# A change to a kernel

A Trainium2 kernel in raw Bass. Each change is traced through the code before it is run; then its result is given, and at the end why.

## The inputs

From the reference program:

~~~python
D_MODEL = 1024
BATCH = 1
SEQ = 512
DEPTH = 1
DEC_BATCH = 1
DEC_SEQ = 1024
PAST_LEN = 128
H_RET = 8
DK_RET = 64
DV_RET = 64
RET_CHUNK = 128
H_MLA = 4
MLA_Q_RANK = 256
MLA_KV_RANK = 128
MLA_NOPE = 128
MLA_ROPE = 64
MLA_V = 128
Q_BLOCK = 128
ROPE_BASE = 10000.0
D_MIX = H_RET * DV_RET + H_MLA * MLA_V
D_IN = 2 * H_RET * DK_RET + 2 * H_RET * DV_RET + MLA_Q_RANK + MLA_KV_RANK + MLA_ROPE
N_GROUPS = 4
EXPERTS_PER_GROUP = 8
N_EXPERTS = N_GROUPS * EXPERTS_PER_GROUP
TOP_K = 2
D_EXPERT = 512
MOE_BLOCK = 128
EPS = 1e-6
kernel_name = 'hymba_retnet_mla_hmoe_encoder'
_drawn_inputs = setup_inputs
def setup_inputs(seed: int = 0) -> dict:
    key = jax.random.key(seed)
    ks = jax.random.split(key, 20)
    f32 = jnp.float32
    nrm = lambda k, shape, scale: jax.random.normal(k, shape, f32) * scale
    base_decay = -(5.0 + jnp.arange(H_RET, dtype=f32)) * math.log(2.0)
    return {
        'x_prompt': nrm(ks[0], (BATCH, SEQ, D_MODEL), 1.0),
        'x_sample': nrm(ks[1], (DEC_BATCH, DEC_SEQ, D_MODEL), 1.0),
        'g_mix': 1.0 + nrm(ks[2], (DEPTH, D_MODEL), 0.01),
        'w_in': nrm(ks[3], (DEPTH, D_MODEL, D_IN), D_MODEL ** -0.5),
        'ret_log_decay': base_decay[None, None, :] + nrm(ks[4], (DEPTH, 2, H_RET), 0.1),
        'ret_gn_g': 1.0 + nrm(ks[5], (DEPTH, H_RET * DV_RET), 0.01),
        'mla_q_norm_g': 1.0 + nrm(ks[6], (DEPTH, MLA_Q_RANK), 0.01),
        'w_q_up': nrm(ks[7], (DEPTH, MLA_Q_RANK, H_MLA * (MLA_NOPE + MLA_ROPE)), MLA_Q_RANK ** -0.5),
        'mla_kv_norm_g': 1.0 + nrm(ks[8], (DEPTH, MLA_KV_RANK), 0.01),
        'w_kv_up': nrm(ks[9], (DEPTH, MLA_KV_RANK, H_MLA * (MLA_NOPE + MLA_V)), MLA_KV_RANK ** -0.5),
        'w_out': nrm(ks[10], (DEPTH, D_MIX, D_MODEL), D_MIX ** -0.5),
        'g_ffn': 1.0 + nrm(ks[11], (DEPTH, D_MODEL), 0.01),
        'w_router_group': nrm(ks[12], (DEPTH, D_MODEL, N_GROUPS), D_MODEL ** -0.5),
        'w_router_expert': nrm(ks[13], (DEPTH, D_MODEL, N_EXPERTS), D_MODEL ** -0.5),
        'w_exp_gate': nrm(ks[14], (DEPTH, N_EXPERTS, D_MODEL, D_EXPERT), D_MODEL ** -0.5),
        'w_exp_up': nrm(ks[15], (DEPTH, N_EXPERTS, D_MODEL, D_EXPERT), D_MODEL ** -0.5),
        'w_exp_down': nrm(ks[16], (DEPTH, N_EXPERTS, D_EXPERT, D_MODEL), D_EXPERT ** -0.5),
        'g_final': 1.0 + nrm(ks[17], (D_MODEL,), 0.01),
    }
def setup_inputs(seed=0):
    import zlib
    import numpy as np
    out = dict(_drawn_inputs(seed))
    spreads = {}
    factors = {'g_mix': 3.03,
     'ret_gn_g': 5.763,
     'mla_q_norm_g': 8.0,
     'mla_kv_norm_g': 7.256,
     'g_ffn': 3.097,
     'g_final': 5.744}
    for name, (base, spread) in spreads.items():
        noise = np.random.default_rng([zlib.crc32(name.encode()), seed]).standard_normal(out[name].shape)
        drawn = base * np.exp(spread * noise) if base else spread * noise
        out[name] = __import__('jax').numpy.asarray(drawn.astype(out[name].dtype))
    for name, factor in factors.items():
        out[name] = (out[name] * factor).astype(out[name].dtype)
    return out
~~~

## The kernel

This version passes the check below. Parts that the changes do not touch are left out, as marked.

~~~python
from contextlib import ExitStack
import numpy as np
import concourse.bass as bass
from concourse import mybir
F32 = mybir.dt.float32
F32R = mybir.dt.float32r
BF16 = mybir.dt.bfloat16
I32 = mybir.dt.int32
U32 = mybir.dt.uint32
ALU = mybir.AluOpType
ACT = mybir.ActivationFunctionType
AX = mybir.AxisListType
P = 128
D = 1024
KD = D // P
SEQS = ((0, 4), (4, 8))
TILES = 12
TOK = TILES * P
HR, DR = 8, 64
RW = HR * DR
HM, NOPE, ROPE, VD = 4, 128, 64, 128
# ... lines 22 to 28 left out
class Steps:
    def __init__(self, eng, sem, per):
        self.eng, self.sem, self.per, self.base, self.n = eng, sem, per, 0, 0
    def begin(self, i):
        self.base, self.n = i * self.per, 0
    def end(self):
        assert self.n == self.per, (self.n, self.per)
    def done(self, ins):
        ins.then_inc(self.sem, 1)
        self.n += 1
    def settle(self):
        self.eng.wait_ge(self.sem, self.base + self.n)
    def chain(self, ins):
        self.done(ins)
        self.settle()
# ... lines 44 to 53 left out
def three_passes(pe, out, st_hi, st_lo, mv_hi, mv_lo, first, last):
    pe.matmul(out, st_hi, mv_hi, start=first, stop=False)
    pe.matmul(out, st_hi, mv_lo, start=False, stop=False)
    return pe.matmul(out, st_lo, mv_hi, start=False, stop=last)
# ... lines 58 to 64 left out
def phase_sem(nc, sems, name):
    sems.append(nc.alloc_semaphore(name))
    return sems[-1]
def phase_project(nc, x_all, w_in, g_mix, g_q, g_kv, rope, ident_d, log_decay, gn_g, dist_d, index_d, span_d, mid, mixT, w_cat, absorb, shared):
    with ExitStack() as ctx:
        def sb(name, shape, dt=F32):
            return ctx.enter_context(nc.sbuf_tensor("a_" + name, shape, dt))
# ... lines 72 to 97 left out
        index, rate, wk = sb("index", [P, 4]), sb("rate", [P, 2, HR]), sb("wk", [P, 2, HR])
# ... lines 99 to 115 left out
        bank = [ctx.enter_context(nc.psum_tensor(f"a_p{i}", [P, 512], F32)) for i in range(8)]
# ... lines 117 to 138 left out
        s_ps, s_sc, s_o, s_osq, s_var, s_ort, s_rs, s_nrm = (
# ... lines 140 to 149 left out
        for first, tiles in SEQS:
# ... lines 151 to 161 left out
        def _(sp):
# ... lines 163 to 168 left out
            def load_w(m):
                k, cols, _, _, raw = piece(m)
                if m >= NST:
                    sp.wait_ge(s_wlo, m - NST + 1)
                sp.dma_start(raw, w_v[:, k, cols]).then_inc(s_raw[m % NST], 16)
# ... lines 174 to 177 left out
            def load_kv(t):
# ... lines 179 to 181 left out
                else:
                    sp.wait_ge(s_o, t - 1)
# ... lines 184 to 197 left out
            sp.dma_start(index[:], index_d).then_inc(s_tabs, 16)
# ... lines 199 to 213 left out
            for t in range(N):
                if t == 4:
                    sp.wait_ge(s_o, 3)
# ... lines 217 to 228 left out
        def _(pool):
            nc.gpsimd.memset(eps[:], EPS).then_inc(s_eps, 1)
            w_v = w_in.rearrange("(p k) n -> p k n", k=KD)
            for m in range(2 * KD, 5 * KD):
                k, cols, _, _, raw = piece(m)
                pool.wait_ge(s_wlo, m - NST + 1)
                pool.dma_start(raw, w_v[:, k, cols]).then_inc(s_raw2[m % NST], 16)
# ... lines 236 to 257 left out
        def _(pe):
# ... lines 259 to 291 left out
            def scores(t, odd):
# ... lines 293 to 302 left out
                for pair in range(HR // 2):
                    cols = slice(pair * P, (pair + 1) * P)
# ... lines 305 to 307 left out
            def outputs(t):
# ... lines 309 to 321 left out
                ins.then_inc(s_o, 1)
# ... lines 323 to 412 left out
        def _(act):
# ... lines 414 to 498 left out
            def square_out(t):
                act.wait_ge(s_o, t + 1)
# ... lines 501 to 572 left out
        def _(dve):
            def lo_of_x(n):
                for b in range(2):
                    cols = slice(b * 512, (b + 1) * 512)
# ... lines 577 to 588 left out
            def center(t):
# ... lines 590 to 593 left out
                nc.vector.tensor_reduce(vm[:], v3, AX.X, ALU.add).then_inc(s_vm, 1)
                dve.wait_ge(s_vm, t + 1)
                nc.vector.scalar_tensor_tensor(out=v3, in0=vm[:].unsqueeze(2).broadcast_to([P, HR, DR]),
                                               scalar=-1.0 / DR, in1=v3, op0=ALU.mult, op1=ALU.add).then_inc(s_vc, 1)
# ... lines 598 to 632 left out
            def scan(t, part):
# ... lines 634 to 636 left out
                for i in due:
# ... lines 638 to 640 left out
                    if t == N - 1:
                        dve.wait_ge(s_qrot, part + 1)
# ... lines 643 to 650 left out
                    nc.vector.tensor_tensor(st[b][rows], st[b][rows], tmp, ALU.add).then_inc(s_scan, 1)
            def key_weights():
                dve.wait_ge(s_exps, 1)
                nc.vector.tensor_scalar(wk[:], wk[:], float(DR) ** -0.5, None, ALU.mult).then_inc(s_wk, 1)
            def decays():
                for h in range(HR):
# ... lines 657 to 660 left out
                    nc.vector.scalar_tensor_tensor(out=dmat[:, h % 2, h // 2, :], in0=dist[:, 1],
                                                   scalar=rate[:, 1, h:h + 1], in1=dtmp, op0=ALU.mult,
                                                   op1=ALU.add).then_inc(s_lin, 1)
                dve.wait_ge(s_dm, HR)
                nc.vector.tensor_scalar(dmat[:], dmat[:], float(DR) ** -0.5, None, ALU.mult).then_inc(s_wk, 1)
# ... lines 666 to 675 left out
            def decayed(t, odd):
                dve.wait_ge(s_ps, 2 * t + odd + 1)
                dve.wait_ge(s_wk, 2)
                if t:
                    dve.wait_ge(s_o, t)
# ... lines 681 to 684 left out
            def weigh_queries(t, r):
                dve.wait_ge(s_qd, 2 * t + r + 1)
                if t:
                    dve.wait_ge(s_o, t)
# ... lines 689 to 692 left out
            def latent(t):
# ... lines 694 to 715 left out
                nc.vector.tensor_tensor(both, kr1[:].unsqueeze(1).broadcast_to([P, 2, DR]),
                                        kr2[:].unsqueeze(1).broadcast_to([P, 2, DR]), ALU.add).then_inc(s_ctok, 1)
            def spread(t):
# ... lines 719 to 721 left out
                nc.vector.tensor_reduce(var[:], o_sb.rearrange("p (h d) -> p h d", h=HR), AX.X,
                                        ALU.add).then_inc(s_var, 1)
# ... lines 724 to 745 left out
            for first, tiles in SEQS:
                nc.vector.memset(st[first][0:DR], 0.0)
                nc.vector.memset(st[first + tiles - 1][DR:P], 0.0).then_inc(s_zero, 1)
# ... lines 749 to 795 left out
def out_piece(shared, table, k, c):
    first = table[k][c] * 512
    return shared[:, first:first + 512]
def phase_latent(nc, mid, w_cat, w_out, rope, ident_d, mixT, absorb, shared):
    SCALE = float(NOPE + ROPE) ** -0.5
    with ExitStack() as ctx:
        def sb(name, shape, dt=F32):
            return ctx.enter_context(nc.sbuf_tensor("c_" + name, shape, dt))
# ... lines 804 to 813 left out
        v_hi, v_lo = sb("v_hi", [P, TILES, P], F32R), sb("v_lo", [P, TILES, P], F32R)
# ... lines 815 to 817 left out
        pT3_hi, pT3_lo = sb("pT_hi", [P, 8, 512], F32R), sb("pT_lo", [P, 8, 512], F32R)
# ... lines 819 to 829 left out
        pt = ctx.enter_context(nc.psum_tensor("c_pt", [P, 1024], F32))
        po = ctx.enter_context(nc.psum_tensor("c_po", [P, 512], F32))
# ... lines 832 to 840 left out
        s_q, s_qhi, s_qlo = sem("q"), sem("qhi"), sem("qlo")
# ... lines 842 to 845 left out
        s_pt, s_phi, s_plo = sem("pt"), sem("phi"), sem("plo")
        s_o, s_oev, s_ost = sem("o"), sem("oev"), [sem("ost0"), sem("ost1")]
        groups = [(0, h, 0) for h in range(HM)] + [(1, h, b) for h in range(HM) for b in (1, 2)]
        NG_ = len(groups)
        units = [(s, h, b, j) for s, h, b in groups for j in range(4)]
        NU = len(units)
        halves = [SEQS[s][1] // 4 for s, _, _, _ in units]
        done = [sum(halves[:u]) for u in range(NU + 1)]
# ... lines 854 to 873 left out
        def _(sp):
# ... lines 875 to 878 left out
            def load_out(i):
# ... lines 880 to 884 left out
                first = RW + i * P if i < HM else (i - HM) * P
                sp.dma_start(o_raw[i % 2], w_out[first:first + P, :]).then_inc(s_oraw[i % 2], 16)
            def keep_out(g):
                _, h, b = groups[g]
                sp.wait_ge(s_oev, g + 1)
# ... lines 890 to 920 left out
            sp.wait_ge(s_ost[0], 16 * NG_ // 2)
            sp.wait_ge(s_ost[1], 16 * NG_ // 2)
        @block.gpsimd
        def _(pool):
            for t in range(TILES):
                pool.wait_ge(s_chi, t + 1)
                cols = slice(t * P, (t + 1) * P)
# ... lines 928 to 935 left out
        def _(pe):
# ... lines 937 to 950 left out
            def queries(g):
# ... lines 952 to 958 left out
                cols = slice(b * 512, (b + 1) * 512)
# ... lines 960 to 963 left out
                ins.then_inc(s_q, 1)
            def rotary(n):
# ... lines 966 to 975 left out
                for j in range(2):
                    for k in range(2):
                        cols = slice((2 * n + j) * P, (2 * n + j + 1) * P)
# ... lines 979 to 999 left out
            def fold(h, c):
# ... lines 1001 to 1008 left out
                cols = slice(c * 512, (c + 1) * 512)
                three_passes(pe, pz[:], w_hi[:, rows], w_lo[:, rows], w_hi[:, cols], w_lo[:, cols],
                             True, True).then_inc(s_f, 1)
            def scores(u):
                s, h, b, j = units[u]
                g = u // 4
                first, tiles = SEQS[s]
# ... lines 1016 to 1019 left out
                pe.wait_ge(s_clo, first + tiles)
# ... lines 1021 to 1030 left out
            def transposes(u, part):
                pe.wait_ge(s_pn, u + 1)
                for i, c in list(enumerate(banks(u)))[part]:
                    if bank_free(u, i):
                        pe.wait_ge(s_plo, bank_free(u, i))
# ... lines 1036 to 1041 left out
            def weigh(g, part):
                s, h, b = groups[g]
                first, tiles = SEQS[s]
                pe.wait_ge(s_plo, done[4 * g + 4])
                if g:
                    pe.wait_ge(s_oev, g)
                else:
                    pe.wait_ge(s_turn, 1)
                pe.wait_ge(s_vlo, 1 if s == 0 else 3)
                for k in range(4 * part, 4 * part + 4):
# ... lines 1052 to 1057 stand in the diff
                elif u in (3, 5, 7, 9):
                    turn((u + 1) // 2)
                elif u in (4, 6):
                    rotary(u // 2 + 2)
# ... lines 1062 to 1075 left out
            for h in range(HM):
                for k in range(2):
                    c0, n0 = (2 * h + k) * P, W_QN + h * 256 + k * P
                    keys = slice(W_KT + h * P, W_KT + (h + 1) * P)
                    ins = three_passes(pe, pt[:, c0:c0 + P], w_hi[:, n0:n0 + P], w_lo[:, n0:n0 + P],
# ... lines 1081 to 1096 left out
            for u in range(NU):
                if u + 2 < NU:
# ... lines 1099 to 1101 left out
                if u >= 4 and u % 4 == 0:
                    weigh(u // 4 - 1, 0)
                transposes(u, slice(0, 1))
                if u > 4 * HM and u % 4 == 0:
                    aside(u + 1)
# ... lines 1107 to 1114 stand in the diff
                act.wait_ge(s_ct[t % 3], 16 * (t // 3 + 1))
                cols = slice(t * P, (t + 1) * P)
                x3 = stage[t % 3].rearrange("p (k i) -> p k i", k=4)
                nc.scalar.copy(cq_hi[:, :, cols], x3[:, 0:2, :])
                nc.scalar.copy(key_hi[:, :, cols], x3[:, 2:4, :]).then_inc(s_chi, 1)
# ... lines 1120 to 1123 left out
            def take_values(b):
                act.wait_ge(s_v, 2 * b + 1)
                nc.scalar.copy(v_hi[:, 4 * b:4 * b + 4, :].rearrange("p t d -> p (t d)"),
                               v_bank(2 * b)[:]).then_inc(s_vhi, 1)
            def take_queries(g):
                act.wait_ge(s_q, g + 1)
# ... lines 1130 to 1149 left out
            def split_mix(k):
                act.wait_ge(s_oraw[k % 2], 16 * (k // 2 + 3))
                act.wait_ge(s_q, 11 if k == 0 else 12)
                if k >= 2:
                    act.wait_ge(s_f, 8)
                for c in range(2):
                    ins = nc.scalar.copy(out_piece(shared, OUT_HI, k, c), o_raw[k % 2][:, c * 512:(c + 1) * 512])
                ins.then_inc(s_ohi, 1)
# ... lines 1158 to 1172 left out
            def take_hi(u, part):
                g, j = u // 4, u % 4
                for i, c in list(enumerate(banks(u)))[part]:
                    act.wait_ge(s_pt, done[u] + i + 1)
                    if g:
                        act.wait_ge(s_o, weighed[g] - (1 if g > HM and i == 0 else 0))
# ... lines 1179 to 1181 left out
            def take_out(g):
                act.wait_ge(s_o, weighed[g + 1])
                if g >= 2:
                    act.wait_ge(s_ost[g % 2], 16 * (g // 2))
                nc.scalar.copy(oT[:, g % 2, :], po[:]).then_inc(s_oev, 1)
            def prepare(u):
# ... lines 1188 to 1205 left out
                    take_turned(5)
                elif u in (10, 11):
                    take_queries(u - 6)
                elif u in (12, 14):
# ... lines 1210 to 1217 stand in the diff
                elif u % 4 == 1 and 21 <= u <= 41:
                    take_fold((u - 17) // 8, (u - 17) // 4 % 2)
                elif u == 16:
                    take_fold(0, 0)
# ... lines 1222 to 1247 left out
            for u in range(NU):
                if u + 1 < NU:
# ... lines 1250 to 1252 left out
                take_hi(u, slice(0, 1))
                if u > 4 * HM and u % 4 == 0:
                    aside(u + 1)
                if u >= 4 and u % 4 == 0:
# ... lines 1257 to 1262 stand in the diff
            def take_m(c):
                cols = slice(c * 512, (c + 1) * 512)
                dve.wait_ge(s_mhi, c + 1)
                nc.vector.scalar_tensor_tensor(out=m_lo[:, cols], in0=pt[:, cols], scalar=SCALE,
                                               in1=m_hi[:, cols].bitcast(F32), op0=ALU.mult,
                                               op1=ALU.subtract).then_inc(s_mlo, 1)
            def take_values(b):
                dve.wait_ge(s_v, 2 * b + 2)
                nc.vector.tensor_copy(v_lo[:, 4 * b:4 * b + 4, :].rearrange("p t d -> p (t d)"),
# ... lines 1272 to 1276 left out
            def rotate(n):
# ... lines 1278 to 1294 left out
                nc.vector.tensor_tensor(rot[:, n % 2, :, :, DR:2 * DR], part1, part2, ALU.add).then_inc(s_rot, 1)
# ... lines 1296 to 1303 left out
            def split_mix(k):
                dve.wait_ge(s_ohi, HM + k + 1)
                for c in range(2):
                    ins = nc.vector.tensor_tensor(out_piece(shared, OUT_LO, k, c), o_raw[k % 2][:, c * 512:(c + 1) * 512],
                                                  out_piece(shared, OUT_HI, k, c).bitcast(F32), ALU.subtract)
                ins.then_inc(s_olo, 1)
# ... lines 1310 to 1318 left out
            def normalize(u):
# ... lines 1320 to 1324 left out
                if u >= 2:
                    dve.wait_ge(s_pt, done[u - 1])
                nc.vector.tensor_scalar(pn_sb[u % 2][:, 0:S], p_sb[u % 2][:, 0:S], share[:, one], None,
                                        ALU.mult).then_inc(s_pn, 1)
            def take_lo(u):
                j = u % 4
                for i, c in enumerate(banks(u)):
                    dve.wait_ge(s_phi, done[u] + i + 1)
                    nc.vector.tensor_tensor(pT3_lo[:, 4 * i:4 * i + 4, j * P:(j + 1) * P],
                                            pt[:, c * 512:(c + 1) * 512].rearrange("p (k i) -> p k i", k=4),
                                            pT3_hi[:, 4 * i:4 * i + 4, j * P:(j + 1) * P].bitcast(F32),
                                            ALU.subtract).then_inc(s_plo, 1)
            def prepare(u):
# ... lines 1338 to 1357 left out
                elif u % 4 == 0 and 20 <= u <= 40:
                    take_queries(u // 4 + 1)
                if u % 4 == 0 and 16 <= u <= 44:
# ... lines 1361 to 1368 stand in the diff
                                    ALU.subtract).then_inc(s_wlo, 1)
            dve.wait_ge(s_whi, 2)
            nc.vector.tensor_tensor(w_lo[:, W_VT:W_QR], w_raw[:, 0:512], w_hi[:, W_VT:W_QR].bitcast(F32),
# ... lines 1372 to 1388 left out
            for u in range(NU):
                normalize(u)
                if u:
                    take_lo(u - 1)
                if u + 2 < NU:
# ... lines 1394 to 1399 stand in the diff
MORE = 2 * ROWS // (P + 1)
AHEAD = 5
NBLK = NE + MORE + AHEAD
NEVER = 1.0e30
NOWHERE = 1 << 20
def raw_span(j):
    return slice(2048 * (j % 2), 2048 * (j % 2 + 1))
KB = 1024
SHARED_WORDS, SPLIT_WORDS, PLAIN_WORDS = 16384, 11264, 25536
class Map:
# ... lines 1410 to 1424 left out
    def add(self, shape, dt=F32):
# ... lines 1426 to 1431 left out
class Experts:
    def __init__(self, shared, split, plain, sem):
# ... lines 1434 to 1436 left out
        self.xT_hi, self.xT_lo = halves.add([P, D], F32R), halves.add([P, D], F32R)
        self.hT_hi, self.hT_lo = halves.add([P, FE], F32R), halves.add([P, FE], F32R)
# ... lines 1439 to 1443 left out
        sb = place.add
        self.ident = sb([P, P])
        self.g_row, self.eps = sb([P, D]), sb([P, 1])
        self.lists = sb([P, NE, 2], I32)
        self.late = [sb([P, 2], I32) for _ in range(2)]
        self.code = [sb([P, 1], I32) for _ in range(2)]
        self.gate = [sb([P, 1]) for _ in range(2)]
# ... lines 1451 to 1457 stand in the diff
        self.s_wlo = [sem(f"wlo{j}") for j in range(6)]
        self.s_gate, self.s_up, self.s_y = sem("gate"), sem("up"), sem("y")
        self.s_pairs, self.s_first = sem("pairs"), sem("first")
    def upper(self, eng, j, n):
        eng.wait_ge(self.s_raw[j], 16 * (n + 1))
        eng.wait_ge((self.s_gate, self.s_up, self.s_y)[j // 2], n)
        cols = raw_span(j)
        eng.copy(self.w_hi[j // 2][:, cols], self.raw[:, j // 2, cols]).then_inc(self.s_whi[j], 1)
    def lower(self, eng, j, n):
        eng.wait_ge(self.s_whi[j], n + 1)
        cols = raw_span(j)
        eng.tensor_tensor(self.w_lo[j // 2][:, cols], self.raw[:, j // 2, cols],
                          self.w_hi[j // 2][:, cols].bitcast(F32), ALU.subtract).then_inc(self.s_wlo[j], 1)
def phase_mix(nc, block, sems, shared, split, plain, acc, ex, mixT, x_all, g_ffn, w_rg, w_re, ident_d, route_d, blocks_d, x_mid,
              h_rows, table, s_tick, s_tock, w_exp):
    with ExitStack() as ctx:
        def sem(name):
            return phase_sem(nc, sems, "d_" + name)
        halves, place = Map(split, 0), Map(plain, ex.end)
        sb = place.add
        blocks, n_pairs, raw = ex.blocks, ex.n_pairs, ex.raw
# ... lines 1479 to 1482 left out
        empty = place.at([P, NE * ROWS // P * 2], I32, 56 * KB)
        upto = place.at([P, MORE + AHEAD, NE], F32, 64 * KB)
        uses = place.at([P, MORE + AHEAD, NE], F32, 68 * KB)
        ident, g_row = ex.ident, ex.g_row
        route = sb([P, 2 * NE + 2 * P])
        e_id, e_grp = route[:, 0:NE], route[:, NE:2 * NE]
        before, ones = route[:, 2 * NE:2 * NE + P], route[:, 2 * NE + P:]
# ... lines 1490 to 1497 left out
        hot = sb([P, 3, NE])
        seen = sb([P, NE])
        prod = sb([P, NE])
        place_, spot = sb([P, 2]), sb([P, 2])
        spot_i = sb([P, 2, 2], I32)
        entry = sb([P, 2, 2, 2], I32)
# ... lines 1504 to 1511 stand in the diff
        po = [acc[:, 1024 * i:1024 * (i + 1)] for i in range(2)]
        pt = acc[:, 2048:3072]
        pr, pp = acc[:, 3072:3584], acc[:, 3584:4096]
        s_const, s_init, s_zero = sem("const"), sem("init"), sem("zero")
        s_in, s_xr = ([sem(f"{n}{i}") for i in range(2)] for n in ("in", "xr"))
        s_mhi, s_mlo, s_po, s_x2, s_sq, s_root, s_rstd, s_h = (
            sem(n) for n in ("mhi", "mlo", "po", "x2", "sq", "root", "rstd", "h"))
        s_ht, s_htev, s_r, s_rev, s_hot, s_pp, s_spot = (sem(n) for n in ("ht", "htev", "r", "rev", "hot", "pp", "spot"))
        s_keep = [sem("keep0"), sem("keep1")]
        s_tab = [sem("tab0"), sem("tab1")]
        s_steps, s_wr, s_match, s_matched = sem("steps"), sem("wr"), sem("match"), sem("matched")
        s_d, s_q, s_odds, s_part, s_count = sem("d"), sem("q"), sem("odds"), sem("part"), sem("count")
        @block.sync
        def _(sp):
# ... lines 1526 to 1534 left out
            def tile(r, half, last):
                t = 2 * r + half
                if not last:
                    behind = not (isinstance(r, int) and r == 0 and half == 0)
# ... lines 1539 to 1546 left out
                if isinstance(r, int) and t == 1:
                    for j in range(6):
                        sp.dma_start(raw[:, j // 2, raw_span(j)],
                                     w_exp[j // 2][0][:, raw_span(j)]).then_inc(ex.s_raw[j], 16)
            pairs(sp, TILES, tile)
        @block.gpsimd
        def _(pool):
            nc.gpsimd.memset(eps[:], EPS).then_inc(s_init, 1)
            spare = empty[:].rearrange("p (m n a) -> p m n a", n=P, a=2)
            nc.gpsimd.iota(spare[:, :, :, 0], pattern=[[0, ROWS * NE // P // P], [1, P]], base=ROWS,
                           channel_multiplier=0)
            nc.gpsimd.iota(spare[:, :, :, 1], pattern=[[0, ROWS * NE // P // P], [0, P]], base=0,
# ... lines 1559 to 1565 stand in the diff
            nc.gpsimd.iota(step_no[:], pattern=[[1, MORE + AHEAD]], base=0, channel_multiplier=0,
                           allow_small_or_imprecise_dtypes=True).then_inc(s_init, 1)
            pool.wait_ge(s_zero, 1)
            pool.dma_start(table.rearrange("(p n) a -> p (n a)", p=P), empty[:]).then_inc(s_tab[1], 16)
            pool.wait_ge(s_tab[1], 16)
            def tile(r, half, last):
# ... lines 1572 to 1578 left out
                if not (isinstance(t, int) and t == 0):
# ... lines 1580 to 1601 left out
        def _(pe):
            def project(t, half):
                pe.wait_ge(s_mlo, t + 1)
                pe.wait_ge(s_x2, t - 1 if not isinstance(t, int) else max(0, t - 1))
                for b in range(2):
                    for k in range(KD):
                        rows = slice(k * P, (k + 1) * P)
                        ins = three_passes(pe, po[half][:, b * 512:(b + 1) * 512], mT_hi[:, half, rows],
# ... lines 1610 to 1613 left out
            pe.wait_ge(s_const, 112)
            def place_in_queue(t):
                pe.wait_ge(s_hot, t + 1)
                pe.matmul(pp[:, 0:NE], before, hot[:, 2, :], start=True, stop=False)
# ... lines 1618 to 1626 stand in the diff
                    project(t + 1, 1 - half)
                if not (isinstance(r, int) and r == 0):
                    match_places(t - 2)
                pe.wait_ge(s_x2, t + 1)
# ... lines 1631 to 1636 left out
                if not (isinstance(t, int) and t == 0):
# ... lines 1638 to 1640 left out
                if isinstance(t, int) and t == 0:
# ... lines 1642 to 1651 left out
            pe.wait_ge(ex.s_first, 1)
            pe.matmul(pp[:, 0:NE], ones, seen[:], start=True, stop=True).then_inc(s_count, 1)
        @block.scalar
        def _(act):
            def split(t, r, half):
                act.wait_ge(s_in[half], 16 * (r + 1))
                act.wait_ge(s_po, t - 1 if not isinstance(t, int) else max(0, t - 1))
# ... lines 1659 to 1667 left out
            def tile(r, half, last):
# ... lines 1669 to 1676 left out
                if not (isinstance(r, int) and r == TILES // 2 - 1):
# ... lines 1678 to 1681 left out
                nc.scalar.activation(part[:], odds[:], ACT.Exp).then_inc(s_part, 1)
            pairs(act, TILES, tile)
            act.wait_ge(s_po, TILES)
            for j in range(4):
                ex.upper(nc.scalar, j, 0)
        @block.vector
        def _(dve):
# ... lines 1689 to 1695 left out
                                    ALU.mult).then_inc(s_wr, 1)
            nc.vector.memset(g8[:], -NEVER)
            nc.vector.memset(seen[:], 0.0)
            dve.wait_ge(s_init, 3)
# ... lines 1700 to 1730 stand in the diff
                                                                 in1=share[:, 0:1], op0=ALU.add, op1=ALU.mult))
                dve.wait_ge(s_tab[half], 16 * t)
                if again:
                    nc.vector.tensor_scalar(entry[:, half, :, 0], entry[:, half, :, 0], float(2 * P), None, ALU.add)
                nc.vector.reciprocal(entry_share[:, half, 0, 1:2], share[:, 1:2])
                queue_steps.chain(nc.vector.tensor_copy(spot_i[:, half, :], spot[:]))
                nc.vector.tensor_tensor(entry_share[:, half, 1, 1:2], entry_share[:, half, 0, 1:2], part[:, NG:],
                                        ALU.mult)
                nc.vector.tensor_copy(pen[:, 0:1], spot[:, 0:1]).then_inc(s_spot, 1)
                queue_steps.end()
            def tile(r, half, last):
# ... lines 1742 to 1746 left out
                nc.vector.tensor_tensor(x2[:, half, :], po[half], xr[:, half, :], ALU.add).then_inc(s_x2, 1)
# ... lines 1748 to 1752 left out
                if not (isinstance(r, int) and r == TILES // 2 - 1):
# ... lines 1754 to 1759 left out
                steps.chain(nc.vector.max(g8max[:], g8[:]))
                settle_waits(dve, s_tock)
                steps.chain(nc.vector.max_index(g8i[:], g8max[:], g8[:]))
                steps.chain(nc.vector.tensor_copy(gf[:], g8i[:, 0:1]))
                steps.chain(nc.vector.tensor_scalar(mask[:], e_grp, gf[:, 0:1], None, ALU.is_equal))
# ... lines 1765 to 1767 left out
                steps.chain(nc.vector.tensor_scalar(pen[:], mask[:], 1.0, NEVER, ALU.subtract, ALU.mult))
                steps.chain(nc.vector.tensor_tensor(lem[:], lem[:], pen[:], ALU.add))
                settle_waits(dve, s_tock)
                steps.chain(nc.vector.max(e8[:], lem[:]))
                settle_waits(dve, s_tock)
                steps.chain(nc.vector.max_index(e8i[:], e8[:], lem[:]))
                steps.chain(nc.vector.tensor_copy(ef[:], e8i[:, 0:2]))
                for c in range(2):
                    ins = nc.vector.tensor_scalar(hot[:, c, :], e_id, ef[:, c:c + 1], None, ALU.is_equal)
                steps.chain(ins)
                nc.vector.tensor_tensor(hot[:, 2, :], hot[:, 0, :], hot[:, 1, :], ALU.add).then_inc(s_hot, 1)
                nc.vector.tensor_scalar(odds[:, 0:NG], g8[:, 0:NG], g8max[:, 0:1], None, ALU.subtract)
                nc.vector.tensor_tensor(odds[:, NG:], e8[:, 1:2], e8[:, 0:1], ALU.subtract).then_inc(s_odds, 1)
                steps.end()
            pairs(dve, TILES, tile)
            queue(TILES - 1, 1, True)
# ... lines 1784 to 1790 stand in the diff
            tail = Steps(dve, s_steps, 0)
            dve.wait_ge(s_count, 1)
            tail.chain(nc.vector.tensor_scalar(many_i[:], pp[:, 0:NE], 1.0, 1.0, ALU.max, ALU.subtract))
            tail.chain(nc.vector.tensor_scalar(many_i[:], many_i[:], 7, None, ALU.logical_shift_right))
            tail.chain(nc.vector.tensor_copy(many[:], many_i[:]))
            tail.chain(nc.vector.tensor_tensor_scan(incl[:], ones[:, 0:NE], many[:], 0.0, ALU.mult, ALU.add))
            shape = [P, MORE + AHEAD, NE]
            tail.chain(nc.vector.tensor_tensor(upto[:], incl[:].unsqueeze(1).broadcast_to(shape),
                                               step_no[:].unsqueeze(2).broadcast_to(shape), ALU.is_le))
            nc.vector.tensor_reduce(who[:], upto[:], AX.X, ALU.add)
            tail.chain(nc.vector.tensor_tensor(uses[:], upto[:], many[:].unsqueeze(1).broadcast_to(shape), ALU.mult))
            nc.vector.tensor_reduce(gone[:], uses[:], AX.X, ALU.add)
            tail.chain(nc.vector.tensor_scalar(who[:], who[:], float(NE - 1), None, ALU.min))
            tail.chain(nc.vector.tensor_tensor(base[:], step_no[:], gone[:], ALU.subtract))
            tail.chain(nc.vector.tensor_scalar(base[:], base[:], 1.0, float(P), ALU.add, ALU.mult))
            nc.vector.tensor_copy(blocks[:, 0, NE:], who[0:1, :])
            nc.vector.tensor_scalar(blocks[:, 1, NE:], base[0:1, :], float(ROWS - P), None, ALU.min)
            tail.chain(nc.vector.tensor_scalar(many_i[:, 0:1], incl[:, NE - 1:NE], float(NE + 1), None, ALU.add))
            tail.chain(nc.vector.tensor_scalar(many_i[:, 0:1], many_i[:, 0:1], 1, None, ALU.logical_shift_right))
            nc.vector.tensor_copy(n_pairs[:, 0:1], many_i[0:1, 0:1])
            nc.vector.tensor_scalar(n_pairs[:, 1:2], many_i[0:1, 0:1], -1.0, None, ALU.add).then_inc(ex.s_pairs, 1)
        return s_h, count_blocks, enter_last, entered
def phase_experts(nc, block, sems, split, plain, acc, ex, w_exp, h_rows, table, s_tick, x_mid, g_final, out, s_normed, count_blocks,
                  enter_last, entered):
    KF = FE // P
    with ExitStack() as ctx:
# ... lines 1817 to 1819 left out
        lists, late, code, xg, y_sb, gate = ex.lists, ex.late, ex.code, ex.xg, ex.y_sb, ex.gate
# ... lines 1821 to 1826 left out
        py, px = acc[:, 0:1024], acc[:, 2048:3072]
# ... lines 1828 to 1831 left out
        s_lists, s_copied, s_coded = sem("lists"), sem("copied"), sem("coded")
# ... lines 1833 to 1842 left out
        def each_block(eng, body):
            for half in range(2):
                body(0, half)
            eng.wait_ge(ex.s_pairs, 1)
# ... lines 1847 to 1882 left out
        def _(pool):
            x_rows = x_mid.rearrange("t p n -> (t p) n")
            by_place = table.rearrange("(r x) a -> r (x a)", x=NE)
            def gather_rows(half, index):
                pool.indirect_dma_start(out=xg[half][:], out_offset=None, in_=h_rows,
                                        in_offset=bass.IndirectOffsetOnAxis(ap=index, axis=0),
                                        bounds_check=ROWS - 1, oob_is_err=False).then_inc(s_xg[half], 16)
            def add_rows(n, half, index):
# ... lines 1891 to 1893 left out
                pool.indirect_dma_start(out=x_rows, out_offset=bass.IndirectOffsetOnAxis(ap=index, axis=0),
                                        in_=y_sb[half][:], in_offset=None, bounds_check=ROWS - 1,
                                        oob_is_err=False, compute_op=ALU.add).then_inc(s_store[half], 16)
            def list_late(half, n):
                row = pool.value_load(blocks[0:1, 1, bass.ds(n, 1)], min_val=0, max_val=ROWS - P)
                e = pool.value_load(blocks[0:1, 0, bass.ds(n, 1)], min_val=0, max_val=NE - 1)
                pool.dma_start(late[half][:], by_place[bass.ds(row, P), bass.ds(2 * e, 2)]).then_inc(s_late[half], 16)
            pool.wait_ge(ex.s_first, 1)
# ... lines 1902 to 1912 stand in the diff
                    pool.wait_ge(s_ya, n - 1)
                    pool.wait_ge(s_yd, n - 1)
                nc.gpsimd.tensor_copy(gate[half], lists[:, n, 1:2].bitcast(F32)).then_inc(s_copied, 1)
                pool.wait_ge(s_xt, 2 * n + 2)
                settle_waits(pool, s_tick)
                if n + 2 < NE - 2:
                    gather_rows(half, lists[:, n + 2, 0:1])
                else:
                    pool.wait_ge(ex.s_pairs, 1)
# ... lines 1922 to 1924 left out
                    gather_rows(half, late[half][:, 0:1])
                if n >= 2:
                    pool.wait_ge(s_store[half], 16 * (n // 2))
                if n:
                    add_rows(n - 1, 1 - half, lists[:, n - 1, 0:1])
            nc.gpsimd.tensor_copy(code[1], lists[:, NE - 3, 0:1]).then_inc(s_coded, 1)
# ... lines 1931 to 1952 left out
        def _(pe):
# ... lines 1954 to 1958 left out
            def take_in(m, acc, n):
                for k in range(KD):
                    if k % 4 == 0:
                        pe.wait_ge(s_wlo[2 * m + k // 4], n + 1)
                    rows, cols = slice(k * P, (k + 1) * P), slice(k * FE, (k + 1) * FE)
# ... lines 1964 to 1966 left out
            def give_out(n, ks):
# ... lines 1968 to 1971 left out
                for k in ks:
                    if k % 2 == 0:
                        pe.wait_ge(s_wlo[4 + k // 2], n + 1)
                    for b in range(2):
                        rows, cols = slice(k * P, (k + 1) * P), slice(k * D + b * 512, k * D + (b + 1) * 512)
# ... lines 1977 to 2060 left out
        def _(dve):
            def split(j, n):
                ex.lower(nc.vector, j, n)
            def rows_lo(n):
                for b in range(2):
                    cols = slice(b * 512, (b + 1) * 512)
# ... lines 2067 to 2150 left out
def build(nc, d, out):
# ... lines 2152 to 2158 left out
    with ExitStack() as ctx:
        s_tick, s_tock = (ctx.enter_context(nc.semaphore(n)) for n in ("tick", "tock"))
        shared = ctx.enter_context(nc.sbuf_tensor("shared", [P, SHARED_WORDS], F32R))
# ... lines 2162 to 2167 left out
        split = ctx.enter_context(nc.sbuf_tensor("split", [P, SPLIT_WORDS], F32R))
        plain = ctx.enter_context(nc.sbuf_tensor("plain", [P, PLAIN_WORDS], F32))
        ex = Experts(shared, split, plain, lambda name: phase_sem(nc, sems, "e_" + name))
        acc = ctx.enter_context(nc.psum_tensor("acc", [P, 4096], F32))
        block = ctx.enter_context(nc.Block())
        s_normed, count_blocks, enter_last, entered = phase_mix(
            nc, block, sems, shared, split, plain, acc, ex, mixT, d["x"], d["g_ffn"], d["w_rg"], d["w_re"], d["ident"],
            d["route"], d["blocks"], x_mid, h_rows.rearrange("(t p) n -> t p n", p=P), table, s_tick, s_tock, w_exp)
        phase_experts(nc, block, sems, split, plain, acc, ex, w_exp, h_rows, table, s_tick, x_mid, d["g_final"], out,
# ... lines 2177 to 2194 left out
~~~

## The check

Each version is built for the chip and then run in the instruction-level simulator with its race detector on. The run must end, and the outputs must be finite and agree with the reference within bounds. A version can fail by a data race, a semaphore race, a deadlock, NaN or inf, wrong values, a read of memory that it has not written, or a refusal by the build. The simulator fills memory that was never written with NaN and refuses most reads of bytes that still belong to an earlier tile.

## Change 1, to the kernel above

~~~diff
--- before.py
+++ after.py
@@ -1052,6 +1052,15 @@
                     ins = three_passes(pe, po[:], v_hi[:, first + k, :], v_lo[:, first + k, :],
                                        pT3_hi[:, k, :], pT3_lo[:, k, :], k == 0, k == tiles - 1)
                 ins.then_inc(s_o, 1)
+            def weigh_last(pair):
+                first, tiles = SEQS[groups[NG_ - 1][0]]
+                pe.wait_ge(s_plo, done[NU - 2 + 2 * pair])
+                pe.wait_ge(s_oev, NG_ - 1)
+                cols = slice(256 * pair, 256 * (pair + 1))
+                for k in range(tiles):
+                    ins = three_passes(pe, po[:, cols], v_hi[:, first + k, :], v_lo[:, first + k, :],
+                                       pT3_hi[:, k, cols], pT3_lo[:, k, cols], k == 0, k == tiles - 1)
+                ins.then_inc(s_o, 1)
             def prepare(u):
                 if u in (0, 1):
                     rotary(u + 2)
@@ -1107,8 +1116,9 @@
                     weigh(u // 4 - 1, 1)
                 transposes(u, slice(1, 2))
                 prepare(u)
-            for part in range(2):
-                weigh(NG_ - 1, part)
+                if u == NU - 2:
+                    weigh_last(0)
+            weigh_last(1)
         @block.scalar
         def _(act):
             def split_tile(t):
@@ -1210,8 +1220,8 @@
                     take_values(u // 2 - 5)
                 if u in (14, 22, 30, 38):
                     split_out(u // 8 - 1)
-                elif u in (39, 42, 45, 46):
-                    split_mix((39, 42, 45, 46).index(u))
+                elif u in (39, 42):
+                    split_mix((39, 42).index(u))
             def aside(u):
                 if u % 4 == 0 and 20 <= u <= 40:
                     take_queries(u // 4 + 1)
@@ -1257,6 +1267,8 @@
                     take_out(u // 4 - 1)
                 take_hi(u, slice(1, 2))
                 prepare(u)
+            split_mix(2)
+            split_mix(3)
             take_out(NG_ - 1)
         @block.vector
         def _(dve):
@@ -1361,8 +1373,8 @@
                     take_fold((u - 16) // 8, (u - 16) // 4 % 2)
                 if u in (14, 22, 30, 38):
                     split_out(u // 8 - 1)
-                elif u in (39, 42, 45, 46):
-                    split_mix((39, 42, 45, 46).index(u))
+                elif u in (39, 42):
+                    split_mix((39, 42).index(u))
             nc.vector.memset(key_lo[DR:P, 1, :].bitcast(F32), 0.0).then_inc(s_zero, 1)
             dve.wait_ge(s_whi, 1)
             nc.vector.tensor_tensor(w_lo[:, 0:W_VT], absorb[:], w_hi[:, 0:W_VT].bitcast(F32),
@@ -1394,6 +1406,8 @@
                     peak(u + 2)
                 prepare(u)
             take_lo(NU - 1)
+            split_mix(2)
+            split_mix(3)
 NE, NG, EPG = 32, 4, 8
 FE = 512
 ROWS = TILES * P
@@ -1451,7 +1465,7 @@
         self.ssq, self.root, self.rstd = sb([P, TILES]), sb([P, TILES]), sb([P, TILES])
         self.blocks = sb([1, 2, NBLK], I32)
         self.n_pairs = sb([1, 2], I32)
-        self.first = sb([P, 2], I32)
+        self.first = sb([P, 1], I32)
         self.end = place.next
         self.s_raw = [sem(f"raw{j}") for j in range(6)]
         self.s_whi = [sem(f"whi{j}") for j in range(6)]
@@ -1504,8 +1518,8 @@
         entry_share = entry.bitcast(F32)
         odds, part = sb([P, NG + 1]), sb([P, NG + 1])
         share = sb([P, 2])
-        spots, match, places, row_id = sb([P, 2]), sb([P, 2, P]), sb([P, P]), sb([P, 1])
-        mine, found = sb([P, 2]), sb([P, 2])
+        match, places, row_id = sb([P, P]), sb([P, P]), sb([P, 1])
+        mine, found = sb([P, 1]), sb([P, 1])
         many_i, many, incl = sb([P, NE], I32), sb([P, NE]), sb([P, NE])
         step_no = sb([P, MORE + AHEAD])
         who, gone, base = (sb([P, MORE + AHEAD]) for _ in range(3))
@@ -1559,7 +1573,7 @@
                            channel_multiplier=0).then_inc(s_zero, 1)
             nc.gpsimd.iota(entry[:, :, :, 0], pattern=[[-P, 2], [0, 2]], base=0,
                            channel_multiplier=1).then_inc(s_init, 1)
-            nc.gpsimd.iota(places[:], pattern=[[1, P]], base=1, channel_multiplier=0,
+            nc.gpsimd.iota(places[:], pattern=[[1, P]], base=0, channel_multiplier=0,
                            allow_small_or_imprecise_dtypes=True)
             nc.gpsimd.iota(row_id[:], pattern=[[0, 1]], base=-ROWS, channel_multiplier=1,
                            allow_small_or_imprecise_dtypes=True)
@@ -1618,9 +1632,7 @@
                 pe.matmul(pp[:, 0:NE], ones, seen[:], start=False, stop=True).then_inc(s_pp, 1)
             def match_places(t):
                 pe.wait_ge(s_match, t + 1)
-                for e in range(2):
-                    ins = pe.matmul(pp[:, 64 + e:65 + e], match[:, e, :], row_id[:], start=True, stop=True)
-                ins.then_inc(s_matched, 1)
+                pe.matmul(pp[:, 64:65], match[:], row_id[:], start=True, stop=True).then_inc(s_matched, 1)
             def tile(r, half, last):
                 t = 2 * r + half
                 if not last:
@@ -1700,31 +1712,27 @@
             dve.wait_ge(s_tab[1], 16)
             split(1, 1)
             steps = Steps(dve, s_d, 11)
-            queue_steps = Steps(dve, s_q, 9)
+            queue_steps = Steps(dve, s_q, 8)
             def queue(t, half, again):
                 queue_steps.begin(t)
                 dve.wait_ge(s_pp, t + 1)
+                queue_steps.chain(nc.vector.tensor_copy(mine[:], pp[:, 0:1]))
+                if isinstance(t, int) and t == 0:
+                    queue_steps.chain(nc.vector.memset(found[:], float(ROWS)))
+                else:
+                    dve.wait_ge(s_matched, t)
+                    nc.vector.tensor_tensor(found[:], found[:], pp[:, 64:65], ALU.add)
+                    queue_steps.chain(nc.vector.tensor_scalar(row_id[:], row_id[:], float(P), None, ALU.add))
                 for c in range(2):
                     nc.vector.tensor_tensor(pen[:] if c else prod[:], hot[:, c, :], pp[:, 0:NE], ALU.mult)
+                nc.vector.tensor_scalar(match[:], places[:], mine[:, 0:1], hot[:, 2, 0:1], ALU.is_equal,
+                                        ALU.mult).then_inc(s_match, 1)
                 queue_steps.chain(nc.vector.tensor_tensor(seen[:], seen[:], hot[:, 2, :], ALU.add))
                 for c in range(2):
                     ins = nc.vector.tensor_reduce(place_[:, c:c + 1], pen[:] if c else prod[:], AX.X, ALU.add)
                 queue_steps.chain(ins)
-                nc.vector.tensor_scalar(spots[:], place_[:], 1.0, None, ALU.add)
                 queue_steps.chain(nc.vector.scalar_tensor_tensor(out=spot[:], in0=place_[:], scalar=float(NE),
                                                                  in1=ef[:], op0=ALU.mult, op1=ALU.add))
-                queue_steps.chain(nc.vector.tensor_scalar(mine[:], hot[:, 0, 0:2], spots[:, 0:1], None, ALU.mult))
-                queue_steps.chain(nc.vector.scalar_tensor_tensor(out=mine[:], in0=hot[:, 1, 0:2], scalar=spots[:, 1:2],
-                                                                 in1=mine[:], op0=ALU.mult, op1=ALU.add))
-                if isinstance(t, int) and t == 0:
-                    queue_steps.chain(nc.vector.memset(found[:], float(ROWS)))
-                else:
-                    dve.wait_ge(s_matched, t)
-                    nc.vector.tensor_tensor(found[:], found[:], pp[:, 64:66], ALU.add)
-                    queue_steps.chain(nc.vector.tensor_scalar(row_id[:], row_id[:], float(P), None, ALU.add))
-                for e in range(2):
-                    ins = nc.vector.tensor_scalar(match[:, e, :], places[:], mine[:, e:e + 1], None, ALU.is_equal)
-                ins.then_inc(s_match, 1)
                 dve.wait_ge(s_part, t + 1)
                 queue_steps.chain(nc.vector.tensor_reduce(share[:, 0:1], part[:, 0:NG], AX.X, ALU.add))
                 queue_steps.chain(nc.vector.scalar_tensor_tensor(out=share[:, 1:2], in0=part[:, NG:], scalar=1.0,
@@ -1784,7 +1792,7 @@
             dve.wait_ge(s_spot, TILES)
             nc.vector.tensor_copy(prod[:, 0:1], spot[:, 0:1]).then_inc(s_spot, 1)
             dve.wait_ge(s_matched, TILES)
-            nc.vector.tensor_tensor(ex.first[:], found[:], pp[:, 64:66], ALU.add).then_inc(ex.s_first, 1)
+            nc.vector.tensor_tensor(ex.first[:], found[:], pp[:, 64:65], ALU.add).then_inc(ex.s_first, 1)
             for j in range(2):
                 ex.lower(nc.vector, j, 0)
         def count_blocks(dve):
@@ -1902,11 +1910,11 @@
             settle_waits(pool, s_tick)
             gather_rows(0, ex.first[:, 0:1])
             enter_last(pool)
-            gather_rows(1, ex.first[:, 1:2])
             entered(pool)
             pool.dma_start(lists.rearrange("p e a -> p (e a)"), by_place[0:P, :]).then_inc(s_lists, 16)
             pool.wait_ge(s_lists, 16)
             settle_waits(pool, s_tick)
+            gather_rows(1, lists[:, 1, 0:1])
             for n in range(NE - 2):
                 half = n % 2
                 if n >= 2:
~~~

### Trace

1. Hunks in order.
 - PE gains `weigh_last(pair)`: PSUM `po`, `pT3_hi/lo`, `v_hi/lo`; waits on `s_plo` and `s_oev`, increments `s_o`. It is called at u == NU-2 and after the loop, in place of two `weigh(NG_ - 1, part)` calls.
 - On ACT and DVE, `split_mix(2)` and `split_mix(3)` leave units 45 and 46 and move past the loop.
 - `ex.first` becomes [P,1]. `spots` goes; `match` becomes [P,P]; `mine` and `found` become [P,1].
 - `places` starts at 0. `match_places` becomes one matmul into `pp[:, 64:65]`.
 - `queue` is reordered with 8 steps, and `s_match` rises earlier. `ex.first` reads `pp[:, 64:65]`.
 - Pool's `gather_rows(1, ...)` moves behind the load of `lists` and takes its index from there.

2. Counts for `weigh_last`. There are 4 + 8 = 12 groups, so NU = 48. `halves` is 1 for 16 units and 2 for 32, so done[46] = 76 and done[48] = 80.
 - Pair 0 waits for `s_plo` 76, so units 0 to 45 are split. Its columns 0:256 are j = 0 and 1 of group 11, units 44 and 45. Pair 1 waits for 80 and takes 256:512, units 46 and 47. These match `j * P:(j + 1) * P` in `take_lo`.
 - Do the high halves lack a wait? `take_lo` waits for `s_phi` before `s_plo` rises, so they are covered. ACT writes columns 256:512 during pair 0, which are disjoint SBUF bytes.

3. Is accumulation in `po` damaged by two `start=True` groups in one bank? Pair 0 runs all 8 k values over columns 0:256 to the end before pair 1 issues. The Trainium skill's PSUM page says the first-matmul flag clears bits over the bank but not data, so the finished sums in 0:256 survive. Pair 1 then overwrites and accumulates in its own columns.
 - Bank conflict: ACT reads `po` in `take_out(10)`, and `pe.wait_ge(s_oev, NG_ - 1)` waits for 11, so that read is over. `take_out(11)` waits for `weighed[12]`. The old tail gave two increments for group 11 and the new one gives two, so the read falls after pair 1.
 - Could `take_hi` of units 46 and 47 be met by pair 0's increment wrongly? Their thresholds are at most `weighed[11]`, reached by `weigh(10, 1)` at u = 44, before pair 0.
 - The dropped `s_vlo` wait at 3 was already passed by PE in `weigh(10, ...)`.

4. Can pair 0 hang PE at u = 46? It needs `take_lo(45)`, which DVE issues at u = 46 after `normalize(46)`. PE has already passed `transposes(46, ...)`, which waits for `s_pn` 47, hence for `normalize(46)`. `take_hi(45)` on ACT needs transposes of unit 45, issued earlier. `take_out(10)` is at ACT's u = 44. Nothing needed lies behind pair 0.

5. `split_mix(2)` and `(3)`. ACT waits for `s_oraw[k % 2]` at 16 * 4 = 64, the fourth load of each slot. Loads for these depend on the splits at 39 and 42, which stay; the load loop itself is left out. Order remains hi 6, 7, 8 and DVE waits for `HM + k + 1` = 7 and 8.
 - ACT's calls precede `take_out(11)`, as before, so no wait reverses. PE's weighing does not wait for `s_ohi` or `s_olo` in the printed lines.
 - The written pieces were already free at 45 and 46, so writing later cannot meet an older reader.

6. Who closes DVE's last `split_mix(3)` before the next phase? Earlier, `s_ost` led back through `take_out(11)` and `take_lo(47)` to it. Now it follows `take_lo(47)`, and sp's final waits do not reach it.
 - PE's later reads of the low pieces sit behind `s_mlo`, a later DVE increment, so those are ordered by DVE's FIFO.
 - The buffers `o_raw` are reused by the next phase only past the end of this block. That crossing is not printed. Pool, idle here after its first tiles, writes `eps` and `empty` at the next phase's start with no printed wait, so the phases need a crossing for every engine. This remains a residual risk, not a shown failure.

7. `queue` by value. `pp[:, 0:NE]` holds the count of earlier tokens per expert, so `mine` is the place for expert 0. `places` is now 0 to 127, and `match` is (j == mine) * hot[:, 2, 0]. The two picks differ, so hot[:, 2, 0] is 0 or 1. The old form used place + 1 with zero meaning absent; the new one masks by multiplication. Same matrix for expert 0.
 - The matmul gives token - ROWS at place j; `found` starts at ROWS, and an empty place keeps ROWS, out of bounds and skipped.

8. `queue` steps: mine 1, found or row_id 2, seen 3, reduce 4, spot 5, share 6 and 7, spot_i 8. `Steps(dve, s_q, 8)` agrees on t = 0, t = 5 and t = 11.
 - Same-engine reads: `mine` is settled before it is a pointer scalar; `prod` and `pen` are settled by the `seen` chain before the reduces; `place_` is settled before `spot`. `found` is covered by the later row_id chain. `hot` was settled through `s_pp`, which follows PE's wait on `s_hot`.
 - Both pointer scalars of `match` are fp32, as the Trainium skill's page on DVE scalar operands requires.

9. Does the earlier `s_match` let PE touch `pp` under a DVE read? The reads of `pp` (mine, found, prod, pen) all stand before `match` on DVE, whose queue is strict FIFO, so the increment follows them.
 - Does PE read `seen` too soon, now that it is updated after `s_match`? `place_in_queue(t + 1)` waits for `s_hot` t + 2, and the write of `hot` for tile t + 1 comes after `queue(t)`, which reads the previous `hot`. That closes it.
 - `match` and `row_id` rewritten under PE: `dve.wait_ge(s_matched, t)` stands before both.
 - Final read: `s_matched` TILES precedes `ex.first`, and PE's next write of `pp` waits for `ex.s_first`.

10. Pool. `lists` is loaded, `s_lists` 16 is waited for and `settle_waits` follows before `gather_rows(1, lists[:, 1, 0:1])`. `by_place` puts expert 1's token ids in [:, 1, 0], the column that `add_rows` uses for n = 1. `enter_last` and `entered` stand before it, so the table is filled. One initial increment on `s_xg[1]` remains. Nothing printed in those calls needs expert 1's rows, so no cycle forms.
 - The map only shrinks; later mix tensors shift down. How the experts phase overlays them is left out, a small open risk.

11. Weighing. No printed line breaks. The riskiest new access is pair 0's early read of `pT3` and write to `po`, closed by `pe.wait_ge(s_plo, done[NU - 2 + 2 * pair])` and `pe.wait_ge(s_oev, NG_ - 1)`. The unseen phase crossing and overlays could, if at fault, show as a data race. The forecast is a pass.

Verdict before the run: it passes the check (chance of passing: 80 in 100).

### Result

The version passed the check. It also gave the right result on a Trainium2 chip.

## Why change 1 passed

A near version failed with a data race:

~~~text
PsumBankConflict: PSUM bank conflict (core 0): PE WRITE(acc) and the earlier DVE READ(acc) both use PSUM bank 7, partitions 0-31, and nothing orders them: the earlier instruction is DVE instruction #807 and engine PE is only synchronized with DVE instructions through #805.
Prior Instruction I-9100 : DVE TensorTensor out=[dt.float32@plain_set+24208:[[25536, 128], [1, 32]]] in=[dt.float32@plain_set+24304:[[25536, 128], [1, 32]], dt.float32@acc_set+3584:[[4096, 128], [1, 32]]] op=AluOpType.mult 
[cut]
~~~

From that version to this one:

~~~diff
--- before.py
+++ after.py
@@ -1724,8 +1724,8 @@
                     nc.vector.tensor_tensor(found[:], found[:], pp[:, 64:65], ALU.add)
                     queue_steps.chain(nc.vector.tensor_scalar(row_id[:], row_id[:], float(P), None, ALU.add))
+                for c in range(2):
+                    nc.vector.tensor_tensor(pen[:] if c else prod[:], hot[:, c, :], pp[:, 0:NE], ALU.mult)
                 nc.vector.tensor_scalar(match[:], places[:], mine[:, 0:1], hot[:, 2, 0:1], ALU.is_equal,
                                         ALU.mult).then_inc(s_match, 1)
-                for c in range(2):
-                    nc.vector.tensor_tensor(pen[:] if c else prod[:], hot[:, c, :], pp[:, 0:NE], ALU.mult)
                 queue_steps.chain(nc.vector.tensor_tensor(seen[:], seen[:], hot[:, 2, :], ALU.add))
                 for c in range(2):
~~~

The easiest place to break is the earlier `s_match` in `queue`. On it PE leaves `pe.wait_ge(s_match, t + 1)` and writes `pp[:, 64:65]`. `pp` is `acc[:, 3584:4096]`, one 2 KiB bank, so any DVE read of `pp` that the same `queue` call issues after that increment shares the bank with the write and nothing orders the two.

In this version the loop that multiplies `hot[:, c, :]` by `pp[:, 0:NE]` stands before the `match` instruction. The reads for `mine`, `found`, `prod` and `pen` all precede the increment on DVE's strict FIFO queue.

The near version put that loop after `.then_inc(s_match, 1)`. Its message names a PE write of `acc`, DVE #807 reading `acc_set+3584` with `mult`, and PE synchronized only through #805. Likely #805 is `match` and #807 the `pen` product, two instructions later. The moved loop is the only difference printed.

The rule comes from the message and the PSUM skill page: two engines on one bank and quadrant must be ordered, even where columns 0:32 and 64:65 do not overlap. The reverse order is held by `dve.wait_ge(s_pp, t + 1)`, as far as PE's printed tile order goes. The chip run of this version gave the right result; no chip run of the near version is shown.

The trace in hindsight. The forecast was right. Step 9 decided it: it lists the four reads of `pp` before `match` and ties the increment to them. Step 11 ranks pair 0 of `weigh_last` as the riskiest access, while the near version broke at `pp`.

Step 8 words one rule too narrowly: the page on DVE scalar operands asks that two pointer scalars share one dtype, not that it be fp32. The recounts hold: `done[46]` is 16 + 60 = 76, `done[48]` is 80, `queue` has 8 counted increments, and `s_oraw` must reach 64 for pieces 2 and 3.

Step 5's claim about the loads, step 9's place of `queue(t)` before the next `hot` write, and step 10's view of `enter_last` and `entered` rest on left-out lines. The pass answers the phase crossing of step 6 and the overlay of step 10 for the simulator; the chip run adds only a right result.

To carry over. When a semaphore increment moves earlier on VectorE, check that every VectorE read of the PSUM bank the released TensorE matmul writes still stands before that increment, other columns of the bank included.
